# A change to a kernel

A Trainium2 kernel in Tile for eight cores. Each change is traced through the code before it is run; then its result is given, and at the end why.

## The inputs

From the reference program:

~~~python
D_MODEL = 1024
BATCH = 1
SEQ = 512
DEPTH = 1
GLA_HEADS = 4
GLA_DK = D_MODEL // 8
GLA_DV = D_MODEL // 4
GLA_GATE_RANK = 16
GLA_TAU = 16.0
GLA_CHUNK = 64
GLA_K_WIDTH = GLA_HEADS * GLA_DK
GLA_V_WIDTH = GLA_HEADS * GLA_DV
ATT_GROUPS = ((128, 1), (512, 4), (2048, 16))
ATT_HEADS_PER_GROUP = 8
ATT_HEAD_DIM = 64
ATT_BLOCK = 128
ROT_DIM = ATT_HEAD_DIM // 4
ROPE_THETA = 500000.0
ATT_QKV_WIDTH = len(ATT_GROUPS) * ATT_HEADS_PER_GROUP * ATT_HEAD_DIM
ATT_OUT_WIDTH = ATT_HEADS_PER_GROUP * ATT_HEAD_DIM
IN_SPLIT_SIZES = (GLA_K_WIDTH, GLA_K_WIDTH, GLA_V_WIDTH, GLA_V_WIDTH, GLA_GATE_RANK,
                  ATT_QKV_WIDTH, ATT_QKV_WIDTH, ATT_QKV_WIDTH, D_MODEL, D_MODEL)
IN_WIDTH = sum(IN_SPLIT_SIZES)
N_EXPERTS = 32
TOP_K = 4
EXPERT_FF = D_MODEL
SWIGLU_LIMIT = 7.0
SWIGLU_ALPHA = 1.702
MOE_BLOCK = 128
EPS = 1e-5
kernel_name = 'hybrid_gla_dilated_attn_moe'
_drawn_inputs = setup_float32
def setup_float32(seed: int = 0) -> dict:
    key = jax.random.key(0)
    ks = jax.random.split(key, 17)
    def nrm(k, shape, scale):
        return jax.random.normal(k, shape, jnp.float32) * scale
    return {
        'x': nrm(ks[0], (BATCH, SEQ, D_MODEL), 1.0),
        'norm_mix_g': 1.0 + nrm(ks[1], (DEPTH, D_MODEL), 0.02),
        'w_in': nrm(ks[2], (DEPTH, D_MODEL, IN_WIDTH), D_MODEL ** -0.5),
        'gla_gate_up': nrm(ks[3], (DEPTH, GLA_GATE_RANK, GLA_K_WIDTH), GLA_GATE_RANK ** -0.5),
        'gla_gate_bias': nrm(ks[4], (DEPTH, GLA_K_WIDTH), 0.1),
        'gla_norm_g': 1.0 + nrm(ks[5], (DEPTH, GLA_DV), 0.02),
        'w_branch_gla': nrm(ks[6], (DEPTH, GLA_V_WIDTH, D_MODEL), GLA_V_WIDTH ** -0.5),
        'w_branch_att': nrm(ks[7], (DEPTH, ATT_OUT_WIDTH, D_MODEL), ATT_OUT_WIDTH ** -0.5),
        'w_mix_out': nrm(ks[8], (DEPTH, D_MODEL, D_MODEL), D_MODEL ** -0.5),
        'norm_ffn_g': 1.0 + nrm(ks[9], (DEPTH, D_MODEL), 0.02),
        'router_w': nrm(ks[10], (DEPTH, D_MODEL, N_EXPERTS), D_MODEL ** -0.5),
        'router_b': nrm(ks[11], (DEPTH, N_EXPERTS), 0.01),
        'expert_w_gate_up': nrm(ks[12], (DEPTH, N_EXPERTS, D_MODEL, 2 * EXPERT_FF), D_MODEL ** -0.5),
        'expert_b_gate_up': nrm(ks[13], (DEPTH, N_EXPERTS, 2 * EXPERT_FF), 0.01),
        'expert_w_down': nrm(ks[14], (DEPTH, N_EXPERTS, EXPERT_FF, D_MODEL), EXPERT_FF ** -0.5),
        'expert_b_down': nrm(ks[15], (DEPTH, N_EXPERTS, D_MODEL), 0.01),
        'norm_final_g': 1.0 + nrm(ks[16], (D_MODEL,), 0.02),
    }
def setup_float32(seed=0):
    import zlib
    import numpy as np
    out = dict(_drawn_inputs(seed))
    spreads = {}
    factors = {'expert_b_gate_up': 8.0, 'expert_b_down': 8.0, 'norm_final_g': 2.859}
    for name, (base, spread) in spreads.items():
        noise = np.random.default_rng([zlib.crc32(name.encode()), seed]).standard_normal(out[name].shape)
        drawn = base * np.exp(spread * noise) if base else spread * noise
        out[name] = jnp.asarray(drawn.astype(out[name].dtype))
    for name, factor in factors.items():
        out[name] = (out[name] * factor).astype(out[name].dtype)
    return out
def setup_inputs():
    return {k: jnp.asarray(v).astype(jnp.bfloat16) for k, v in setup_float32(0).items()}
~~~

## The kernel

This version passes the check below.

~~~python
import numpy as np
import ml_dtypes
from concourse import mybir
import concourse.bass as bass
BF = mybir.dt.bfloat16
F32 = mybir.dt.float32
FH = mybir.dt.float16
A = mybir.AluOpType
AF = mybir.ActivationFunctionType
RG = [list(range(8))]
EPS = 1e-5
CAP = 96
ALLC = ("core_a", "core_b", "hbm")
def input_shard_spec():
    return {
        "gla_gate_up": (None, None, ("core_a", "core_b")),
        "gla_gate_bias": (None, ("core_a", "core_b")),
        "gla_norm_g": (None, "hbm"),
        "w_branch_gla": (None, None, ALLC),
        "w_branch_att": (None, None, ALLC),
        "w_mix_out": (None, ALLC, None),
        "expert_w_gate_up": (None, ALLC, None, None),
        "expert_b_gate_up": (None, ALLC, None),
        "expert_w_down": (None, ALLC, None, None),
    }
def _tables():
    bf = ml_dtypes.bfloat16
    ident = np.eye(128, dtype=np.float32)
    ii = np.arange(128)
    NEG = -1e30
    q, k = ii[:, None], ii[None, :]
    g0 = np.concatenate([np.where(k >= q, 0.0, NEG), np.where(k <= q, 0.0, NEG)], 1)
    def dil(d):
        off = np.where((q - k) % d == 0, 0.0, NEG)
        dg = np.where(((q - k) % d == 0) & (k <= q), 0.0, NEG)
        return np.concatenate([off, off, off, dg], 1)
    masks = np.concatenate([g0, dil(4), dil(16)], 1)
    j, i = ii[:, None], ii[None, :]
    glam = ((j // 64 == i // 64) & (j <= i)).astype(np.float32)
    ustrict = (j < i).astype(np.float32)
    rot = np.zeros((128, 128), np.float32)
    for h in range(2):
        for m in range(8):
            rot[h * 64 + m + 8, h * 64 + m] = 1
            rot[h * 64 + m, h * 64 + m + 8] = 1
    cb = np.concatenate([rot, glam, ustrict, masks], 1).astype(bf)
    ident = ident.astype(bf)
    inv = 500000.0 ** (-np.arange(8, dtype=np.float32) * (2.0 / 16))
    ang = (np.arange(512, dtype=np.float32)[:, None] * inv[None, :]).astype(np.float32)
    c, s = np.cos(ang).T, np.sin(ang).T
    C = np.ones((64, 512), np.float32)
    S = np.zeros((64, 512), np.float32)
    C[0:8] = c
    C[8:16] = c
    S[0:8] = -s
    S[8:16] = s
    ct = np.tile(C, (2, 1)).astype(np.float16)
    st = np.tile(S, (2, 1)).astype(np.float32)
    return ident, cb, ct, st
def kernel(tc, ins, outs):
    nc = tc.nc
    out = outs[0]
    id_np, cb_np, ct_np, st_np = _tables()
    id_d = nc.inline_tensor(id_np, name="id_tab")
    cb_d = nc.inline_tensor(cb_np, name="cb_tab")
    ct_d = nc.inline_tensor(ct_np, name="ct_tab")
    st_d = nc.inline_tensor(st_np, name="st_tab")
    pid = nc.sync.partition_id()
    hid = pid // 2
    oth = nc.s_assert_within(pid + 1 - 2 * (pid - 2 * hid), 0, 7)
    w_in = ins["w_in"]
    def dma(o, i):
        return nc.sync.dma_start(out=o, in_=i)
    def tt(o, a, b, op, eng=None):
        return (eng or nc.vector).tensor_tensor(out=o, in0=a, in1=b, op=op)
    def ts(o, i, s1, op0, s2=None, op1=None, eng=None):
        kw = {} if op1 is None else dict(op1=op1)
        return (eng or nc.vector).tensor_scalar(out=o, in0=i, scalar1=s1, scalar2=s2, op0=op0, **kw)
    def stt(o, a, s, b, op0, op1, **kw):
        return nc.vector.scalar_tensor_tensor(out=o, in0=a, scalar=s, in1=b, op0=op0, op1=op1, **kw)
    def act(o, i, f, **kw):
        return nc.scalar.activation(out=o, in_=i, func=f, **kw)
    def mm(o, l, r, st, sp, **kw):
        return nc.tensor.matmul(o, lhsT=l, rhs=r, start=st, stop=sp, **kw)
    def exch(out_, in_, **kw):
        with tc.collective(replica_groups=RG, shared_outs=[out_], sems=1) as cc:
            (s,) = cc.sems
            inc = cc.remote_dma_broadcast_einops(out_, in_, remote_sem=s, **kw)
            return cc.wait_inc(s, inc, acquire=[out_]).ins
    import contextlib
    es = contextlib.ExitStack()
    with es:
        cst = es.enter_context(tc.sbuf_pool(name="cst", bufs=1))
        wp = es.enter_context(tc.sbuf_pool(name="wp", bufs=3))
        pe_cm = tc.sbuf_pool(name="pe", bufs=1)
        pe = pe_cm.__enter__()
        psa = es.enter_context(tc.psum_pool(name="psa", bufs=4))
        pool = [psa]
        def ps(shape=(128, 512), dt=F32):
            return pool[0].tile(list(shape), dt, tag="ps", name="ps")
        def bank(tag, bufs, esz):
            n = 2048 if tag == "t2" else {"b8": 8192, "b4": 4096, "t1": 1024}[tag]
            def f(shape, dt, name):
                return cst.tile(shape, dt, tag=tag, bufs=bufs, name=name)
            return f
        b8 = bank("b8", 2, 0)
        b4 = bank("b4", 4, 0)
        t2 = bank("t2", 5, 0)
        t1 = bank("t1", 3, 0)
        ones = cst.tile([128, 128], BF, name="ones")
        nc.vector.memset(ones[:], 1.0)
        xT = pe.tile([128, 8, 512], FH, name="xT")
        rmask = pe.tile([128, 512], BF, name="rmask")
        nc.vector.memset(rmask[:], 1.0)
        nc.vector.memset(rmask[:].rearrange("p (c i) -> p c i", i=64)[:, :, 0:1], 0.0)
        def warm(rhs, n):
            p = ps()
            for i in range(n):
                mm(p[:, 0:rhs.shape[-1]], ones[:], rhs, True, True)
        ident = cst.tile([128, 128], BF, name="ident")
        dma(ident[:], id_d[:])
        x_sb = pe.tile([128, 4, 1024], BF, name="x_sb", offset=0)
        for b in range(4):
            dma(x_sb[:, b, :], ins["x"][0, b * 128:(b + 1) * 128, :])
        vr = pe.tile([26, 128], BF, name="vr")
        dma(vr[0:8, :], ins["norm_mix_g"][0].rearrange("(k p) -> k p", p=128))
        dma(vr[8:16, :], ins["norm_ffn_g"][0].rearrange("(k p) -> k p", p=128))
        dma(vr[16:24, :], ins["norm_final_g"].rearrange("(k p) -> k p", p=128))
        dma(vr[24:25, :], ins["gla_gate_bias"][0:1, :])
        dma(vr[25:26, :], ins["gla_norm_g"][0:1, :])
        c128 = pid * 128
        c64 = pid * 64
        def wload(dst, off, n):
            dma(dst, w_in[0, :, bass.ds(off, n)].rearrange("(k p) n -> p k n", p=128))
        R1 = 16384
        wV = pe.tile([128, 8, 464], BF, name="wV", offset=R1)
        wA = [pe.tile([128, 8, 128], BF, name="wA%d" % i, offset=R1 + 7424 + 2048 * i) for i in range(8)]
        R2 = R1 + 7424 + 16384
        wload(wA[0][:, :, 0:64], c64 + 3088, 64)
        wload(wA[0][:, :, 64:128], c64 + 3600, 64)
        wload(wV[:, :, 448:464], 3072, 16)
        wload(wV[:, :, 192:320], c128 + 1024, 128)
        wload(wV[:, :, 320:448], oth * 128 + 1024, 128)
        for g in range(3):
            wload(wV[:, :, g * 64:(g + 1) * 64], c64 + (6160 + g * 512), 64)
        wload(wA[1][:, :, 0:64], c64 + 4624, 64)
        wload(wA[1][:, :, 64:128], c64 + 5136, 64)
        cb = cst.tile([128, 128], BF, name="ustr")
        rg = pe.tile([128, 256], BF, name="rg")
        dma(rg[:], cb_d[:, 0:256])
        rot, glam = rg[:, 0:128], rg[:, 128:256]
        ct = pe.tile([128, 512], FH, name="ct", offset=R2 + 2048)
        dma(ct[:], ct_d[:])
        st = pe.tile([128, 512], F32, name="st", offset=R2)
        dma(st[:], st_d[:])
        wload(wA[2][:, :, 0:64], c64 + 4112, 64)
        wload(wA[2][:, :, 64:128], c64 + 5648, 64)
        gup = pe.tile([16, 128], BF, name="gup")
        dma(gup[:], ins["gla_gate_up"][0])
        wload(wA[3][:], hid * 128, 128)
        wload(wA[4][:], hid * 128 + 512, 128)
        masks = pe.tile([128, 1280], BF, name="masks")
        dma(masks[:], cb_d[:, 384:384 + 1280])
        mslice = lambda g, n: masks[:, {0: 256, 1: 768, 2: 1280}[g] - n:{0: 256, 1: 768, 2: 1280}[g]]
        wload(wA[5][:], c128 + 2048, 128)
        wload(wA[6][:], c128 + 7696, 128)
        wload(wA[7][:], c128 + 8720, 128)
        xo = pe.tile([64, 1024], BF, name="xo")
        dma(xo[:], ins["x"][0, bass.ds(c64, 64), :])
        wbg = t2([128, 8, 128], BF, "wbg")
        dma(wbg[:], ins["w_branch_gla"][0].rearrange("(s p) n -> p s n", p=128))
        wba = t2([64, 8, 128], BF, "wba")
        dma(wba[:], ins["w_branch_att"][0].rearrange("(s p) n -> p s n", p=64))
        wmix = t2([128, 1024], BF, "wmix")
        dma(wmix[:], ins["w_mix_out"][0])
        ustr = cb
        dma(ustr[:], cb_d[:, 256:384])
        rw_b = cst.tile([128, 8, 32], BF, name="rw_b")
        dma(rw_b[:], ins["router_w"][0].rearrange("(k p) n -> p k n", p=128))
        rb_b = cst.tile([64, 32], BF, name="rb_b")
        dma(rb_b[:], ins["router_b"][0:1, :].broadcast_to([64, 32]))
        bdn = cst.tile([32, 1024], BF, name="bdn")
        dma(bdn[:], ins["expert_b_down"][0])
        br = pe.tile([32, 256], BF, name="br")
        dma(br[:], ins["expert_b_gate_up"][0].rearrange("e (t n) -> (e t) n", n=256))
        def wsrc(e, i):
            return ins["expert_w_gate_up"][0, e, :, i * 1024:(i + 1) * 1024] if i < 2 else ins["expert_w_down"][0, e]
        def wtile(pool_, e, i, gate=None):
            t = pool_.tile([128, 8, 1024], BF, tag="w", name="w")
            src = wsrc(e, i)
            for q in range(4):
                if gate is not None:
                    with tc.issue_after(gate):
                        nc.gpsimd.tensor_copy(t[0:1, 2 * q, 0:1], ident[0:1, 0:1])
                dma(t[:, 2 * q:2 * q + 2], src[q * 256:(q + 1) * 256].rearrange("(k p) n -> p k n", p=128))
            return t
        wt = {}
        order = [(e, i) for e in range(4) for i in range(3)]
        for e, i in order[:3]:
            wt[e, i] = wtile(wp, e, i)
        identh = cst.tile([128, 128], FH, name="identh")
        mh1 = cst.tile([128, 1], F32, name="mh1")
        nc.vector.memset(mh1[:], -0.5)
        epst = cst.tile([128, 1], F32, name="epst")
        nc.vector.memset(epst[:], EPS)
        nc.scalar.preload_act_table_set("natural_log_exp_and_others")
        ssq = cst.tile([128, 4], F32, name="ssq")
        rss, xss, pts = [], [None] * 4, [None] * 4
        def x_sq(b):
            junk = pe.tile([128, 1024], BF, name="junk%d" % b, offset=12288 + 2048 * (b % 2))
            if b == 0:
                stt(junk[:], x_sb[:, b, :], 1.0, x_sb[:, b, :], A.mult, A.mult, accum_out=ssq[:, b:b + 1])
            else:
                act(junk[:], x_sb[:, b, :], AF.Square, accum_out=ssq[:, b:b + 1])
        def x_ts(b):
            rs = cst.tile([128, 1], F32, name="rs", bufs=4)
            ts(rs[:], ssq[:, b:b + 1], 1.0 / 1024, A.mult, EPS, A.add)
            nc.gpsimd.tensor_tensor(out=rs[:], in0=rs[:], in1=mh1[:], op=A.pow)
            rss.append(rs)
        def x_xs(b):
            xs = pe.tile([128, 1024], FH, name="xs%d" % b, offset=8192 + 2048 * (b % 2))
            ts(xs[:], x_sb[:, b, :], rss[b][:, 0:1], A.mult)
            p = ps(shape=(128, 1024), dt=FH)
            for k in range(8):
                nc.tensor.transpose(p[:, k * 128:(k + 1) * 128], xs[:, k * 128:(k + 1) * 128], identh[:])
            pts[b] = p
        def x_ev(b):
            pv = pts[b][:].rearrange("p (k j) -> p k j", k=8)
            tt(xT[:, 0:5, b * 128:(b + 1) * 128], pv[:, 0:5, :], gmix[:, 0:5].unsqueeze(2).broadcast_to([128, 5, 128]), A.mult)
            for k in range(5, 8):
                act(xT[:, k, b * 128:(b + 1) * 128], pv[:, k, :], AF.Copy, scale=gmix[:, k:k + 1])
        ET = mybir.EngineType
        with tc.manual_schedule(engines={ET.PE, ET.DVE, ET.Activation}):
            warm(rmask[:], 14)
            nc.vector.tensor_copy(identh[:], ident[:])
            for b in range(4):
                x_sq(b)
            p = ps(dt=BF)
            nc.tensor.transpose(p[:, 0:26], vr[:], ident[0:26, 0:26])
            vec = cst.tile([128, 26], F32, name="vec")
            gmix, gffn, gfin, gbias, gng = vec[:, 0:8], vec[:, 8:16], vec[:, 16:24], vec[:, 24:25], vec[:, 25:26]
            x_ts(0)
            x_ts(1)
            x_xs(0)
            nc.vector.tensor_copy(vec[:], p[:, 0:26])
            warm(rmask[:], 2)
            x_xs(1)
            x_ts(2)
            x_ev(0)
            warm(rmask[:], 2)
            x_xs(2)
            x_ts(3)
            x_ev(1)
            warm(rmask[:], 3)
            x_xs(3)
            x_ev(2)
            warm(rmask[:], 4)
            x_ev(3)
        def proj(t):
            p = ps()
            for k in range(8):
                mm(p[:], wA[t][:, k, :], xT[:, k, :], k == 0, k == 7)
            return p
        roped = [None] * 3
        lows = [None] * 3
        def rope_tile(t):
            p = proj(t)
            raw = pe.tile([128, 512], FH, name="raw%d" % t, offset=R2 + 3072 + 1024 * (t % 2))
            nc.scalar.copy(raw[:], p[:])
            p2 = ps()
            mm(p2[:], rot, raw[:], True, True)
            o = pe.tile([128, 512], FH, name="ro%d" % t)
            ta = pe.tile([128, 512], FH, name="ta")
            tt(o[:], raw[:], ct[:], A.mult, eng=nc.gpsimd)
            tt(ta[:], p2[:], st[:], A.mult)
            tt(o[:], o[:], ta[:], A.add)
            lo = pe.tile([64, 512], FH, name="lo%d" % t)
            nc.scalar.copy(lo[:], o[64:128, :])
            roped[t], lows[t] = o, lo
        rope_tile(0)
        avt = pe.tile([128, 4, 192], FH, name="avt")
        gvt = pe.tile([128, 4, 256], FH, name="gvt")
        glt = pe.tile([128, 4, 16], FH, name="glt")
        for b in range(4):
            p = ps()
            for k in range(8):
                mm(p[:, 0:464], xT[:, k, b * 128:(b + 1) * 128], wV[:, k, :], k == 0, k == 7)
            nc.vector.tensor_copy(glt[:, b, :], p[:, 448:464])
            nc.scalar.copy(avt[:, b, :], p[:, 0:192])
            nc.scalar.copy(gvt[:, b, :], p[:, 192:448])
        p = ps(dt=FH)
        for b in range(4):
            nc.tensor.transpose(p[0:16, b * 128:(b + 1) * 128], glt[:, b, :], identh[:])
        glrT = pe.tile([16, 512], FH, name="glrT", offset=12288)
        nc.vector.tensor_copy(glrT[:], p[0:16, :])
        zp = ps()
        mm(zp[:], gup[:], glrT[:], True, True)
        s32 = lambda name, i: pe.tile([128, 512], F32, name=name, offset=2048 * i)
        za, zm, bcs, e1, e2 = s32("za", 0), s32("zm", 1), s32("bcs", 2), s32("e1", 3), s32("e2", 4)
        act(za[:], zp[:], AF.Abs, bias=gbias)
        act(za[:], za[:], AF.Exp, scale=-1.0)
        act(za[:], za[:], AF.Ln, bias=1.0)
        ts(zm[:], zp[:], gbias, A.add, 0.0, A.min)
        tt(zm[:], zm[:], za[:], A.subtract)
        nc.vector.tensor_tensor_scan(out=bcs[:], data0=rmask[:], data1=zm[:], initial=0.0, op0=A.mult, op1=A.add)
        lnb = cst.tile([128, 1], F32, name="lnb")
        nc.vector.memset(lnb[:], float(np.log(128.0 ** -0.5)))
        dec = pe.tile([128, 8], F32, name="dec")
        act(e2[:], bcs[:], AF.Exp, scale=-1.0 / 16)
        act(dec[:], bcs[:].rearrange("p (c i) -> p c i", i=64)[:, :, 63], AF.Exp, scale=1.0 / 16)
        act(e1[:], bcs[:], AF.Exp, scale=1.0 / 16, bias=lnb[:, 0:1])
        rope_tile(1)
        rope_tile(2)
        qT = [roped[0][0:64, :], lows[0][:], roped[2][0:64, :]]
        kT = [roped[1][0:64, :], lows[1][:], lows[2][:]]
        qe = pe.tile([128, 512], BF, name="qe")
        ke = pe.tile([128, 512], BF, name="ke")
        kd = pe.tile([128, 512], BF, name="kd")
        ysa = t1([64, 512], FH, "ysa")
        oh = []
        def gla_k():
            p = proj(4)
            tt(ke[:], p[:], e2[:], A.mult)
            tt(kd[:].rearrange("p (c i) -> p c i", i=64), ke[:].rearrange("p (c i) -> p c i", i=64),
               dec[:].unsqueeze(2).broadcast_to([128, 8, 64]), A.mult)
            p = proj(3)
            tt(qe[:], p[:], e1[:], A.mult)
        def gla_state():
            p = ps(dt=BF)
            for b in range(4):
                nc.tensor.transpose(p[:, b * 128:(b + 1) * 128], kd[:, b * 128:(b + 1) * 128], ident[:])
            kdt = pe.tile([128, 4, 128], BF, name="kdt")
            nc.scalar.copy(kdt[:].rearrange("p b n -> p (b n)"), p[:])
            atp = ps()
            for b in range(4):
                s = slice(b * 128, (b + 1) * 128)
                mm(atp[:, s], ke[:, s], qe[:, s], True, True)
            at = pe.tile([128, 512], BF, name="at")
            tt(at[:].rearrange("p (b i) -> p b i", b=4), atp[:].rearrange("p (b i) -> p b i", b=4),
               glam.unsqueeze(1).broadcast_to([128, 4, 128]), A.mult)
            sprev = None
            up = [None, None]
            stb = pe.tile([128, 7, 256], BF, name="stb", offset=12288)
            for n in range(7):
                h0 = (n % 2) * 64
                if n % 4 < 2:
                    up[n % 2] = ps()
                pn = up[n % 2][:, (n % 4) // 2 * 256:(n % 4) // 2 * 256 + 256]
                mm(pn, kdt[h0:h0 + 64, n // 2, :], gvt[h0:h0 + 64, n // 2, :], True, True)
                stf = pe.tile([128, 256], F32, name="stf", bufs=2)
                if n == 0:
                    nc.vector.tensor_copy(stf[:], pn)
                else:
                    stt(stf[:], sprev[:], dec[:, n:n + 1], pn, A.mult, A.add)
                sprev = stf
                nc.gpsimd.tensor_copy(stb[:, n, :], stf[:])
            for half in range(2):
                p = ps()
                vs = slice(half * 128, half * 128 + 128)
                for b in range(4):
                    mm(p[:, b * 128:(b + 1) * 128], gvt[:, b, vs], at[:, b * 128:(b + 1) * 128], True, False, skip_group_check=True)
                    for n in (2 * b, 2 * b + 1):
                        if n > 0:
                            mm(p[:, n * 64:(n + 1) * 64], stb[:, n - 1, vs], qe[:, n * 64:(n + 1) * 64], False, n == 2 * b + 1, skip_group_check=True)
                oh.append(p)
        def sigm(o, z, tmp):
            ts(tmp, z, -80.0, A.max)
            act(tmp, tmp, AF.Exp, scale=-1.0)
            act(tmp, tmp, AF.Ln, bias=1.0)
            act(o, tmp, AF.Exp, scale=-1.0)
        s32b = lambda name: pe.tile([128, 512], F32, name=name, offset={"gz": R1 + 7424 + 6144, "gs": R1 + 7424 + 8192, "rsd": R2, "gt": R2 + 3072}[name])
        gs, gz = s32b("gs"), s32b("gz")
        def gla_gr():
            p = proj(5)
            ts(gz[:], p[:], gng, A.mult)
            sigm(gs[:], p[:], gs[:])
            tt(gz[:], gz[:], gs[:], A.mult)
        def gla_out():
            ssp = ps()
            for half in (1, 0):
                sq = pe.tile([128, 512], BF, name="sq%d" % half, offset=R1 + 5120 + 1024 * half)
                act(sq[:], oh[half][:], AF.Square)
                mm(ssp[:], ones[:], sq[:], half == 1, half == 0)
            rsd = s32b("rsd")
            act(rsd[:], ssp[:], AF.Ln, scale=1.0 / 256, bias=epst[:, 0:1])
            act(rsd[:], rsd[:], AF.Exp, scale=-0.5)
            tt(gz[:], gz[:], oh[0][:], A.mult)
            ysg = pe.tile([128, 512], FH, name="ysg")
            tt(ysg[:], gz[:], rsd[:], A.mult)
            yg_all = b8([128, 8, 512], FH, "yg_all")
            exch(yg_all[:], ysg[:], repeat="R p f -> S p R f")
            return yg_all
        def att(qb):
            nks = [min(qb + 1, 2), qb + 1, qb + 1]
            nblk = sum(nks)
            tot = nblk * 128
            parts = [[0, 1], [2]] if nblk > 8 else [[0, 1, 2]]
            mx = pe.tile([128, 8], F32, name="mx", bufs=2)
            pr = pe.tile([128, 1280], FH, name="pr%d" % qb, offset=R1 + 2560 * (qb % 2))
            done = []
            base = 0
            for pi, gs_ in enumerate(parts):
                sc = pool[0].tile([128, 1024], F32, tag="sc", bufs=2, name="sc")
                segs = []
                off = 0
                for g in gs_:
                    n = nks[g] * 128
                    a = off
                    while a < off + n:
                        e_ = min((a // 512 + 1) * 512, off + n)
                        segs.append((g, a, e_, a - off, n))
                        a = e_
                    off += n
                for g, a, e_, o, n in segs:
                    mm(sc[:, a:e_], ident[:], mslice(g, n)[:, o:o + e_ - a], a % 512 == 0, False, skip_group_check=True)
                for g, a, e_, o, n in segs:
                    k0 = (qb + 1) * 128 - n + o
                    mm(sc[:, a:e_], qT[g][:, qb * 128:(qb + 1) * 128], kT[g][:, k0:k0 + e_ - a], False, True, skip_group_check=True)
                nc.vector.tensor_reduce(out=mx[:, 4 * pi:4 * pi + 1], in_=sc[:, 0:off], axis=mybir.AxisListType.X, op=A.max)
                done.append((sc, off, base))
                base += off
            if len(parts) > 1:
                tt(mx[:, 0:1], mx[:, 0:1], mx[:, 4:5], A.max)
            ts(mx[:, 1:2], mx[:, 0:1], -0.125, A.mult)
            for pi, (sc, n, o) in enumerate(done):
                act(pr[:, o:o + n], sc[:, 0:n], AF.Exp, scale=0.125, bias=mx[:, 1:2], accum_out=mx[:, 2 + 3 * pi:3 + 3 * pi])
            if len(parts) > 1:
                tt(mx[:, 2:3], mx[:, 2:3], mx[:, 5:6], A.add)
            nc.vector.reciprocal(mx[:, 3:4], mx[:, 2:3])
            ts(pr[:, 0:tot], pr[:, 0:tot], mx[:, 3:4], A.mult)
            prT = pe.tile([128, 10, 128], FH, name="prT%d" % qb, offset=R1 + 7424 + 2560 * (qb % 2))
            for s0 in range(0, nblk, 5):
                m = min(5, nblk - s0)
                p = ps(shape=(128, 1024), dt=FH)
                for i in range(m):
                    nc.tensor.transpose(p[:, i * 128:(i + 1) * 128], pr[:, (s0 + i) * 128:(s0 + i + 1) * 128], identh[:])
                cp = nc.vector.tensor_copy if s0 else nc.scalar.copy
                cp(prT[:, s0:s0 + m, :].rearrange("p a b -> p (a b)"), p[:, 0:m * 128])
            blk = 0
            otp = ps()
            for g in range(3):
                for kb in range(qb + 1 - nks[g], qb + 1):
                    mm(otp[0:64, 0:128], avt[:, kb, g * 64:(g + 1) * 64], prT[:, blk, :], blk == 0, blk == nblk - 1)
                    blk += 1
            nc.scalar.copy(ysa[:, qb * 128:(qb + 1) * 128], otp[0:64, 0:128])
        sgs = []
        def gates():
            for t in (6, 7):
                p = proj(t)
                z = cst.tile([128, 512], FH, name="sg%d" % t)
                zt = s32b("gt")
                sigm(z[:], p[:], zt[:])
                sgs.append(z)
        gla_k()
        gla_gr()
        gla_state()
        att(3)
        att(2)
        yg_all = gla_out()
        gates()
        att(1)
        att(0)
        ya_all = b8([64, 8, 512], FH, "ya_all")
        m1 = exch(ya_all[:], ysa[:], repeat="R p f -> S p R f")
        p = ps(dt=BF)
        for k in range(8):
            nc.tensor.transpose(p[:, k * 64:(k + 1) * 64], xo[:, k * 128:(k + 1) * 128], ident[0:64, 0:64])
        xoT = t1([128, 512], BF, "xoT")
        nc.scalar.copy(xoT[:], p[:])
        p = ps(dt=BF)
        for two in range(2):
            nc.tensor.transpose(p[:, two * 32:two * 32 + 32], br[:, bass.ds(two, 128, step=2)], ident[0:32, 0:32])
        bgu = cst.tile([128, 2, 4, 8], F32, name="bgu")
        nc.vector.tensor_copy(bgu[:].rearrange("p a b c -> p (a b c)"), p[:, 0:64])
        rw = cst.tile([128, 8, 32], F32, name="rw")
        tt(rw[:], rw_b[:], gffn.unsqueeze(2).broadcast_to([128, 8, 32]), A.mult, eng=nc.gpsimd)
        rbf = cst.tile([64, 32], F32, name="rbf")
        nc.gpsimd.tensor_copy(rbf[:], rb_b[:])
        pe_cm.__exit__(None, None, None)
        wp2 = es.enter_context(tc.sbuf_pool(name="wp2", bufs=5, reuse_waits="tile"))
        wt[order[3]] = wtile(wp2, *order[3])
        wt[order[4]] = wtile(wp2, *order[4], gate=m1)
        pg = ps()
        for s in range(8):
            mm(pg[:], wbg[:, s, :], yg_all[:, s, :], s == 0, s == 7)
        mg = t2([128, 512], F32, "mg")
        tt(mg[:], pg[:], sgs[0][:], A.mult)
        pat = ps()
        for s in range(8):
            mm(pat[:], wba[:, s, :], ya_all[:, s, :], s == 0, s == 7)
        mgb = t1([128, 512], BF, "mgb")
        mga = cst.tile([128, 512], F32, name="mga")
        tt(mga[:], pat[:], sgs[1][:], A.mult)
        tt(mgb[:], mg[:], mga[:], A.add)
        rcv2 = []
        for hf in range(2):
            snd2 = b4([128, 8, 4, 64], BF, "snd2")
            for d in range(4):
                dt = hf * 4 + d
                p = ps()
                mm(p[:], wmix[:, dt * 128:(dt + 1) * 128], mgb[:], True, True)
                src = p[:].rearrange("p (r j) -> p r j", r=8)
                if dt % 2:
                    nc.vector.tensor_copy(snd2[:, :, d, :], src)
                else:
                    nc.scalar.copy(snd2[:, :, d, :], src)
            r_ = b4([128, 8, 256], BF, "rcv2")
            m2 = exch(r_[:], snd2[:].rearrange("p r d j -> p r (d j)"), rearrange="R p S f -> S p R f")
            rcv2.append(r_)
        warm(snd2[:].rearrange("p r d j -> p (r d j)")[:, 0:512], 4)
        wt[order[5]] = wtile(wp2, *order[5], gate=m2)
        hT = cst.tile([128, 512], F32, name="hT")
        hnTb = t1([128, 512], FH, "hnTb")
        sp_ = ps()
        lp = ps()
        for hf in range(2):
            s_ = slice(hf * 256, hf * 256 + 256)
            hp = ps()
            mm(hp[:, 0:256], ident[:], xoT[:, s_], True, False)
            for s in range(8):
                mm(hp[:, 0:256], ident[:], rcv2[hf][:, s, :], False, s == 7)
            nc.vector.tensor_copy(hT[:, s_], hp[:, 0:256])
            sq2 = cst.tile([128, 256], BF, name="sq2", bufs=2)
            act(sq2[:], hT[:, s_], AF.Square)
            nc.vector.tensor_copy(hnTb[:, s_], hT[:, s_])
            for k in range(4):
                mm(sp_[0:64, 0:1], sq2[:, k * 64:(k + 1) * 64], ones[:, 0:1], hf == 0 and k == 0, hf == 1 and k == 3)
            for k in range(4):
                kk = hf * 4 + k
                mm(lp[0:64, 0:32], hT[:, kk * 64:(kk + 1) * 64], rw[:, kk, :], kk == 0, kk == 7)
        def rstd_of(sp, nm_):
            r = cst.tile([64, 1], F32, name=nm_)
            ts(r[:], sp[0:64, 0:1], 1.0 / 1024, A.mult, EPS, A.add)
            nc.gpsimd.tensor_tensor(out=r[:], in0=r[:], in1=mh1[0:64, :], op=A.pow)
            return r
        r2 = rstd_of(sp_, "r2")
        p = ps(shape=(128, 1024), dt=FH)
        for k in range(8):
            nc.tensor.transpose(p[0:64, k * 128:(k + 1) * 128], hnTb[:, k * 64:(k + 1) * 64], identh[:])
        hnk = t2([64, 1024], FH, "hnk")
        act(hnk[:], p[0:64, :], AF.Copy, scale=r2[:, 0:1])
        lg = cst.tile([64, 32], F32, name="lg")
        stt(lg[:], lp[0:64, 0:32], r2[:, 0:1], rbf[:], A.mult, A.add)
        mx8 = cst.tile([64, 8], F32, name="mx8")
        nc.vector.max(out=mx8[:], in_=lg[:])
        nm = cst.tile([64, 1], F32, name="nm")
        ts(nm[:], mx8[:, 0:1], -1.0, A.mult)
        gex = cst.tile([64, 32], F32, name="gex")
        act(gex[:], lg[:], AF.Exp, bias=nm[:, 0:1])
        gsum = cst.tile([64, 2], F32, name="gsum")
        nc.vector.memset(mx8[:, 4:8], 3.0e38)
        lg2 = cst.tile([64, 32], F32, name="lg2")
        nc.vector.match_replace(out=lg2[:], in_to_replace=mx8[:], in_values=lg[:], imm_value=-3.0e38)
        msk = cst.tile([64, 32], F32, name="msk")
        tt(msk[:], lg2[:], lg[:], A.not_equal)
        stt(gex[:], gex[:], 1.0, msk[:], A.mult, A.mult, accum_out=gsum[:, 0:1])
        nc.vector.reciprocal(gsum[:, 1:2], gsum[:, 0:1])
        gd = cst.tile([64, 32], F32, name="gd")
        ts(gd[:], gex[:], gsum[:, 1:2], A.mult)
        ga = cst.tile([128, 4, 4], F32, name="ga")
        exch(ga[:], gd[:], rearrange="R (j p) (S e) -> S (R p) j e", sizes=dict(j=4, p=16))
        warm(hnTb[:], 16)
        hn_all = cst.tile([128, 4, 1024], FH, name="hn_all")
        m3 = exch(hn_all[:], hnk[:], repeat="R (j p) f -> S (R p) j f", sizes=dict(j=4, p=16))
        for n_ in range(6, 8):
            wt[order[n_]] = wtile(wp2, *order[n_], gate=m3)
        gdb = cst.tile([64, 32], BF, name="gdb")
        nc.vector.tensor_copy(gdb[:], gd[:])
        p = ps(dt=BF)
        nc.tensor.transpose(p[0:32, 0:64], gdb[:], ident[0:64, 0:64])
        gdT = cst.tile([32, 64], BF, name="gdT")
        nc.vector.tensor_copy(gdT[:], p[0:32, 0:64])
        pqs = [pool[0].tile([128, 1024], F32, tag="sc", bufs=2, name="pq%d" % i) for i in range(2)]
        for t_ in pqs:
            nc.vector.memset(t_[:], 0.0)
        for n_ in range(8, 12):
            wt[order[n_]] = wtile(wp if n_ < 11 else wp2, *order[n_])
        mk = cst.tile([128, 16], BF, name="mk")
        gav = ga[:].rearrange("p j e -> p (j e)")
        ts(mk[:], gav, 0.0, A.is_gt)
        pp = ps()
        mm(pp[:, 0:16], ustr[:], mk[:], True, False, skip_group_check=True)
        for sh in (1, 2, 3):
            mm(pp[:, 4 * sh:16], ones[:], mk[:, 0:16 - 4 * sh], False, False, skip_group_check=True)
        pos = cst.tile([128, 16], F32, name="pos")
        ts(pos[:], mk[:], -10000.0, A.mult, 10000.0, A.add)
        tt(pos[:], pos[:], pp[:, 0:16], A.add)
        for j in range(4):
            mm(pp[:, 16:20], ones[:], mk[:, 4 * j:4 * j + 4], False, j == 3, skip_group_check=True)
        cnt = cst.tile([1, 4], mybir.dt.int32, name="cnt")
        ts(cnt[:], pp[0:1, 16:20], 1.0, A.max, float(CAP), A.min)
        iot = cst.tile([128, CAP], FH, name="iot")
        nc.gpsimd.iota(iot[:], pattern=[[1, CAP]], base=0, channel_multiplier=0, allow_small_or_imprecise_dtypes=True)
        P = cst.tile([128, 4, 4, CAP], FH, name="P")
        for e in range(4):
            for j in range(4):
                ts(P[:, j, e, :], iot[:], pos[:, j * 4 + e:j * 4 + e + 1], A.is_equal)
        xg = b8([128, 8, 4, CAP], BF, "xg")
        for eh in range(2):
            for k in range(8):
                p = ps()
                for j in range(4):
                    mm(p[:, 0:2 * CAP], hn_all[:, j, k * 128:(k + 1) * 128], P[:, j, 2 * eh:2 * eh + 2, :].rearrange("p e s -> p (e s)"), j == 0, j == 3)
                o = xg[:, k, 2 * eh:2 * eh + 2, :].rearrange("p e s -> p (e s)")
                if k % 2:
                    ts(o, p[:, 0:2 * CAP], gffn[:, k:k + 1], A.mult)
                else:
                    act(o, p[:, 0:2 * CAP], AF.Copy, scale=gffn[:, k:k + 1])
        srs = [nc.tensor.shape_register(e) for e in range(4)]
        regs = [nc.tensor.value_load(cnt[0:1, e:e + 1], min_val=1, max_val=CAP) for e in range(4)]
        nc.tensor.move_shape(srs, [((1, regs[e]), (1, 1), (1, 1), (1, 1)) for e in range(4)])
        PT = [t2([CAP, 2, 512], FH, "PT") for _ in range(2)]
        ysb = b8([CAP, 4, 1024], BF, "ysb")
        def pgt(e):
            pgm = cst.tile([128, 4, CAP], FH, name="pgm", bufs=2)
            for j in range(4):
                c = j * 4 + e
                ts(pgm[:, j, :], iot[:], pos[:, c:c + 1], A.is_equal, gav[:, c:c + 1], A.mult)
            p = ps(dt=FH)
            for j in range(4):
                nc.tensor.transpose(p[0:CAP, j * 128:(j + 1) * 128], pgm[:, j, :], identh[:])
            nc.scalar.copy(PT[e // 2][:, e % 2, :], p[0:CAP, :])
        def gate_up(e):
            aT = []
            for q in range(2):
                pq = pqs[q]
                for two in (0, 1):
                    for f in range(4):
                        ft = q * 4 + f
                        for k in range(8):
                            mm(pq[:, two * 512 + f * CAP:two * 512 + (f + 1) * CAP].shape_from_register(srs[e]), wt[e, q][:, k, bass.ds(f * 256 + two, 128, step=2)], xg[:, k, e, :].shape_from_register(srs[e]), k == 0, k == 7)
                pgu = [pq[:, 0:512], pq[:, 512:1024]]
                m_ = lambda name, bufs: cst.tile([128, 4, CAP], FH if name != "ub" else BF, name=name, tag=name, bufs=bufs)
                pv = lambda p: p[:, 0:4 * CAP].rearrange("p (f s) -> p f s", f=4)
                bb = lambda two: bgu[:, two, e, q * 4:q * 4 + 4].unsqueeze(2).broadcast_to([128, 4, CAP])
                gb = cst.tile([128, 4, CAP], F32, name="gb", bufs=1)
                tt(gb[:], pv(pgu[0]), bb(0), A.add)
                ts(gb[:], gb[:], 7.0, A.min)
                gl = m_("gl", 2)
                act(gl[:], gb[:], AF.Sigmoid, scale=1.702)
                ub = cst.tile([128, 4, CAP], F32, name="ub", bufs=1)
                tt(ub[:], pv(pgu[1]), bb(1), A.add)
                ts(ub[:], ub[:], 7.0, A.min, -7.0, A.max)
                a_ = m_("aT", 4)
                tt(gb[:], gb[:], gl[:], A.mult)
                stt(a_[:], ub[:], 1.0, gb[:], A.add, A.mult)
                aT.append(a_)
            return aT
        def down(e, aT):
            for hh in range(2):
                p = ps()
                for f in range(8):
                    mm(p[0:CAP, :], aT[f // 4][:, f % 4, :], wt[e, 2][:, f, hh * 512:(hh + 1) * 512], f == 0, f == 7)
                cp = nc.scalar.copy if hh else nc.vector.tensor_copy
                cp(ysb[:, e, hh * 512:(hh + 1) * 512], p[0:CAP, :])
        prev = None
        for e in range(4):
            cur = gate_up(e)
            pgt(e)
            if prev is not None:
                down(e - 1, prev)
            prev = cur
        down(3, prev)
        rcv4 = []
        for hf in range(2):
            snd4 = b4([128, 8, 4, 64], BF, "snd4")
            for d in range(4):
                k = hf * 4 + d
                p = ps()
                for e in range(4):
                    mm(p[:], ysb[:, e, k * 128:(k + 1) * 128], PT[e // 2][:, e % 2, :], e == 0, e == 3)
                src = p[:].rearrange("p (j r q) -> p j r q", j=4, r=8)
                dst = snd4[:, :, d, :].rearrange("p r (j q) -> p j r q", j=4)
                if k % 2:
                    nc.vector.tensor_copy(dst, src)
                else:
                    nc.scalar.copy(dst, src)
            r_ = b4([128, 8, 256], BF, "rcv4")
            exch(r_[:], snd4[:].rearrange("p r d j -> p r (d j)"), rearrange="R p S f -> S p R f")
            rcv4.append(r_)
        h2b = t1([128, 512], BF, "h2b")
        sp4 = ps()
        for hf in range(2):
            s_ = slice(hf * 256, hf * 256 + 256)
            fp = ps()
            for k in range(4):
                kk = hf * 4 + k
                mm(fp[:, k * 64:(k + 1) * 64], bdn[:, kk * 128:(kk + 1) * 128], gdT[:], k == 0, False, skip_group_check=True)
            for s in range(8):
                mm(fp[:, 0:256], ident[:], rcv4[hf][:, s, :], False, s == 7, skip_group_check=True)
            h2 = cst.tile([128, 256], F32, name="h2", bufs=1)
            tt(h2[:], fp[:, 0:256], hT[:, s_], A.add)
            sq4 = cst.tile([128, 256], BF, name="sq2", bufs=2)
            act(sq4[:], h2[:], AF.Square)
            v3 = lambda ap: ap.rearrange("p (k j) -> p k j", k=4)
            tt(v3(h2b[:, s_]), v3(h2[:]), gfin[:, hf * 4:hf * 4 + 4].unsqueeze(2).broadcast_to([128, 4, 64]), A.mult)
            for k in range(4):
                mm(sp4[0:64, 0:1], sq4[:, k * 64:(k + 1) * 64], ones[:, 0:1], hf == 0 and k == 0, hf == 1 and k == 3)
        r4 = rstd_of(sp4, "r4")
        p = ps(shape=(128, 1024), dt=BF)
        for k in range(8):
            nc.tensor.transpose(p[0:64, k * 128:(k + 1) * 128], h2b[:, k * 64:(k + 1) * 64], ident[:])
        ob = t2([64, 1024], BF, "ob")
        for hf in range(2):
            s_ = slice(hf * 512, hf * 512 + 512)
            if hf:
                ts(ob[:, s_], p[0:64, s_], r4[:, 0:1], A.mult)
            else:
                act(ob[:, s_], p[0:64, s_], AF.Copy, scale=r4[:, 0:1])
            oall = b4([128, 4, 512], BF, "oall")
            exch(oall[:], ob[:, s_], repeat="R (j p) f -> S (R p) j f", sizes=dict(j=4, p=16))
            for j in range(4):
                eng = nc.sync if j % 2 else nc.scalar
                eng.dma_start(out=out[0].rearrange("(r j p) f -> j r p f", r=8, j=4)[j, :, :, s_], in_=oall[:, j, :])
~~~

## The check

Each version is built for the chip and then run in the instruction-level simulator with its race detector on. The run must end, and the outputs must be finite and agree with the reference within bounds. A version can fail by a data race, a semaphore race, a deadlock, NaN or inf, wrong values, a read of memory that it has not written, or a refusal by the build. The simulator fills memory that was never written with NaN and refuses most reads of bytes that still belong to an earlier tile. Tile gives a tile its slot at its first write; tiles of one tag take their slots in the order in which the code first writes them, while other ready work may be reordered; a deadlock over slots is found when the kernel is built.

## Change 1, to the kernel above

~~~diff
--- before.py
+++ after.py
@@ -488,13 +488,13 @@
         pat = ps()
         for s in range(8):
             mm(pat[:], wba[:, s, :], ya_all[:, s, :], s == 0, s == 7)
-        mgb = t1([128, 512], BF, "mgb")
+        mgb = t1([128, 512], FH, "mgb")
         mga = cst.tile([128, 512], F32, name="mga")
         tt(mga[:], pat[:], sgs[1][:], A.mult)
         tt(mgb[:], mg[:], mga[:], A.add)
         rcv2 = []
         for hf in range(2):
-            snd2 = b4([128, 8, 4, 64], BF, "snd2")
+            snd2 = b4([128, 8, 4, 64], FH, "snd2")
             for d in range(4):
                 dt = hf * 4 + d
                 p = ps()
@@ -504,7 +504,7 @@
                     nc.vector.tensor_copy(snd2[:, :, d, :], src)
                 else:
                     nc.scalar.copy(snd2[:, :, d, :], src)
-            r_ = b4([128, 8, 256], BF, "rcv2")
+            r_ = b4([128, 8, 256], FH, "rcv2")
             m2 = exch(r_[:], snd2[:].rearrange("p r d j -> p r (d j)"), rearrange="R p S f -> S p R f")
             rcv2.append(r_)
         warm(snd2[:].rearrange("p r d j -> p (r d j)")[:, 0:512], 4)
@@ -518,7 +518,7 @@
             hp = ps()
             mm(hp[:, 0:256], ident[:], xoT[:, s_], True, False)
             for s in range(8):
-                mm(hp[:, 0:256], ident[:], rcv2[hf][:, s, :], False, s == 7)
+                mm(hp[:, 0:256], identh[:], rcv2[hf][:, s, :], False, s == 7)
             nc.vector.tensor_copy(hT[:, s_], hp[:, 0:256])
             sq2 = cst.tile([128, 256], BF, name="sq2", bufs=2)
             act(sq2[:], hT[:, s_], AF.Square)
@@ -589,6 +589,14 @@
             mm(pp[:, 16:20], ones[:], mk[:, 4 * j:4 * j + 4], False, j == 3, skip_group_check=True)
         cnt = cst.tile([1, 4], mybir.dt.int32, name="cnt")
         ts(cnt[:], pp[0:1, 16:20], 1.0, A.max, float(CAP), A.min)
+        thr = cst.tile([1, 4, 5], F32, name="thr")
+        for i in range(5):
+            ts(thr[:, :, i], pp[0:1, 16:20], float(CAP * (i + 1)), A.is_gt)
+        npf = cst.tile([1, 5], F32, name="npf")
+        nc.vector.tensor_reduce(out=npf[:, 0:4], in_=thr[:], op=A.add, axis=mybir.AxisListType.X)
+        nc.vector.tensor_reduce(out=npf[:, 4:5], in_=npf[:, 0:4], op=A.add, axis=mybir.AxisListType.X)
+        npi = cst.tile([1, 5], mybir.dt.int32, name="npi")
+        nc.vector.tensor_copy(npi[:], npf[:])
         iot = cst.tile([128, CAP], FH, name="iot")
         nc.gpsimd.iota(iot[:], pattern=[[1, CAP]], base=0, channel_multiplier=0, allow_small_or_imprecise_dtypes=True)
         P = cst.tile([128, 4, 4, CAP], FH, name="P")
@@ -609,9 +617,10 @@
         srs = [nc.tensor.shape_register(e) for e in range(4)]
         regs = [nc.tensor.value_load(cnt[0:1, e:e + 1], min_val=1, max_val=CAP) for e in range(4)]
         nc.tensor.move_shape(srs, [((1, regs[e]), (1, 1), (1, 1), (1, 1)) for e in range(4)])
+        nps = [nc.values_load(npi[0:1, i:i + 1], min_val=0, max_val=20) for i in range(5)]
         PT = [t2([CAP, 2, 512], FH, "PT") for _ in range(2)]
         ysb = b8([CAP, 4, 1024], BF, "ysb")
-        def pgt(e):
+        def pgt(e, dst=None):
             pgm = cst.tile([128, 4, CAP], FH, name="pgm", bufs=2)
             for j in range(4):
                 c = j * 4 + e
@@ -619,16 +628,19 @@
             p = ps(dt=FH)
             for j in range(4):
                 nc.tensor.transpose(p[0:CAP, j * 128:(j + 1) * 128], pgm[:, j, :], identh[:])
-            nc.scalar.copy(PT[e // 2][:, e % 2, :], p[0:CAP, :])
-        def gate_up(e):
+            nc.scalar.copy(PT[e // 2][:, e % 2, :] if dst is None else dst, p[0:CAP, :])
+        def gate_up(e, w=None, xs_=None):
             aT = []
+            dyn = (lambda ap: ap.shape_from_register(srs[e])) if w is None else (lambda ap: ap)
+            w = w or [wt[e, 0], wt[e, 1]]
+            xs_ = xg[:, :, e, :] if xs_ is None else xs_
             for q in range(2):
                 pq = pqs[q]
                 for two in (0, 1):
                     for f in range(4):
                         ft = q * 4 + f
                         for k in range(8):
-                            mm(pq[:, two * 512 + f * CAP:two * 512 + (f + 1) * CAP].shape_from_register(srs[e]), wt[e, q][:, k, bass.ds(f * 256 + two, 128, step=2)], xg[:, k, e, :].shape_from_register(srs[e]), k == 0, k == 7)
+                            mm(dyn(pq[:, two * 512 + f * CAP:two * 512 + (f + 1) * CAP]), w[q][:, k, bass.ds(f * 256 + two, 128, step=2)], dyn(xs_[:, k, :]), k == 0, k == 7)
                 pgu = [pq[:, 0:512], pq[:, 512:1024]]
                 m_ = lambda name, bufs: cst.tile([128, 4, CAP], FH if name != "ub" else BF, name=name, tag=name, bufs=bufs)
                 pv = lambda p: p[:, 0:4 * CAP].rearrange("p (f s) -> p f s", f=4)
@@ -646,13 +658,15 @@
                 stt(a_[:], ub[:], 1.0, gb[:], A.add, A.mult)
                 aT.append(a_)
             return aT
-        def down(e, aT):
+        def down(e, aT, w=None, dst=None):
+            w = w or wt[e, 2]
+            dst = ysb[:, e, :] if dst is None else dst
             for hh in range(2):
                 p = ps()
                 for f in range(8):
-                    mm(p[0:CAP, :], aT[f // 4][:, f % 4, :], wt[e, 2][:, f, hh * 512:(hh + 1) * 512], f == 0, f == 7)
+                    mm(p[0:CAP, :], aT[f // 4][:, f % 4, :], w[:, f, hh * 512:(hh + 1) * 512], f == 0, f == 7)
                 cp = nc.scalar.copy if hh else nc.vector.tensor_copy
-                cp(ysb[:, e, hh * 512:(hh + 1) * 512], p[0:CAP, :])
+                cp(dst[:, hh * 512:(hh + 1) * 512], p[0:CAP, :])
         prev = None
         for e in range(4):
             cur = gate_up(e)
@@ -661,6 +675,32 @@
                 down(e - 1, prev)
             prev = cur
         down(3, prev)
+        acc = b8([128, 8, 512], BF, "acc")
+        nc.vector.memset(acc[:], 0.0)
+        with tc.If(nps[4] > 0):
+            for e in range(4):
+                with tc.For_i(0, nps[e], 1):
+                    pe_ = pos[:].rearrange("p (j e) -> p j e", e=4)[:, :, e]
+                    ts(pe_, pe_, -float(CAP), A.add)
+                    w = [wtile(wp, e, i) for i in range(3)]
+                    Pf = cst.tile([128, 4, CAP], FH, name="pgm", bufs=2)
+                    for j in range(4):
+                        ts(Pf[:, j, :], iot[:], pos[:, j * 4 + e:j * 4 + e + 1], A.is_equal)
+                    xf = t2([128, 8, CAP], BF, "xf")
+                    for k in range(8):
+                        p = ps()
+                        for j in range(4):
+                            mm(p[:, 0:CAP], hn_all[:, j, k * 128:(k + 1) * 128], Pf[:, j, :], j == 0, j == 3)
+                        ts(xf[:, k, :], p[:, 0:CAP], gffn[:, k:k + 1], A.mult)
+                    a_ = gate_up(e, w, xf)
+                    PTf = t1([CAP, 512], FH, "PTf")
+                    pgt(e, PTf[:])
+                    yf = t2([CAP, 1024], BF, "yf")
+                    down(e, a_, w[2], yf[:])
+                    for k in range(8):
+                        p = ps()
+                        mm(p[:], yf[:, k * 128:(k + 1) * 128], PTf[:], True, True)
+                        tt(acc[:, k, :], acc[:, k, :], p[:], A.add)
         rcv4 = []
         for hf in range(2):
             snd4 = b4([128, 8, 4, 64], BF, "snd4")
@@ -671,10 +711,7 @@
                     mm(p[:], ysb[:, e, k * 128:(k + 1) * 128], PT[e // 2][:, e % 2, :], e == 0, e == 3)
                 src = p[:].rearrange("p (j r q) -> p j r q", j=4, r=8)
                 dst = snd4[:, :, d, :].rearrange("p r (j q) -> p j r q", j=4)
-                if k % 2:
-                    nc.vector.tensor_copy(dst, src)
-                else:
-                    nc.scalar.copy(dst, src)
+                tt(dst, src, acc[:, k, :].rearrange("p (j r q) -> p j r q", j=4, r=8), A.add)
             r_ = b4([128, 8, 256], BF, "rcv4")
             exch(r_[:], snd4[:].rearrange("p r d j -> p r (d j)"), rearrange="R p S f -> S p R f")
             rcv4.append(r_)
~~~

### Trace

1. The diff, hunk by hunk.
 - `mgb`, `snd2`, `rcv2` go from BF to FH, two bytes each, on tags t1 and b4. The reduction matmul takes `identh`.
 - New cst tiles `thr` [1,4,5] F32, `npf` [1,5] F32 and `npi` [1,5] int32 are filled from `pp[0:1, 16:20]`.
 - `nps`: five values loaded from `npi`.
 - `pgt`, `gate_up` and `down` gain optional operands with the old ones as defaults.
 - `acc` (tag b8) is zeroed. A `tc.If` holds four `For_i` loops that use wp, "pgm", t2 (`xf`, `yf`), t1 (`PTf`), "ps" and `pqs`, and decrement `pos` in place.
 - The `snd4` evacuation becomes a vector add of PSUM and `acc`.

2. FH change. `mm(p[:], wmix[...], mgb[:])` is BF by FH, a mix the kernel already runs in `wbg` by `yg_all`. `snd2` keeps 8·4·64·2 = 4096 bytes and `rcv2` 8·256·2 = 4096, so b4 is unchanged. Sender and receiver of the exchange are both FH. `identh` is written in the manual schedule by `tensor_copy(identh[:], ident[:])`. In `hp` the first matmul is BF by BF and the next eight FH by FH, all into fp32 PSUM with one start. Fp16 range holds values of this size, with more mantissa than before.

3. Counts. `ts(thr[:, :, i], pp[0:1, 16:20], ...)` writes 4 strided fp32 values for i = 0..4, against thresholds 96, 192, 288, 384, 480. With 512 tokens the pass count beyond the first is at most 5, so five thresholds suffice. The first reduce takes [1,4,5] to [1,4], the second takes [1,4] to [1,1]; all columns of `npf` are written before the copy to `npi`. The sum is at most 20, the stated `max_val`. `pp` columns 16:20 are complete after the j == 3 matmul, and `cnt` reads the same bytes.

4. SBUF space: is there room for three more cst tiles? Bytes per partition, padded to 32. Banks: b8 16384, b4 16384, t2 10240, t1 3072, sum 46080. Other cst tiles up to `identh`: ones, ident, ustr 768; rw_b 512; rb_b 64; bdn 2048; identh 256: 3648. mh1, epst, ssq 96; rs 128; vec 128; lnb 32: 4032. sg6, sg7 2048; bgu 256; rw 1024; rbf 128; mga, hT 4096; sq2 1024: 12608. Router tiles r2, mx8, nm, gsum 128; lg, gex, lg2, msk, gd 640; ga 64: 13440. hn_all 8192; gdb, gdT 192; mk, pos, cnt 128; iot 192; P 3072: 25216. pgm 1536; gl 1536; aT 3072; gb, ub 3072; h2 1024; r4 32: 35488. With the banks 81568. wp 49152 and wp2 81920 bring 212640. Added: thr 96, npf 32, npi 32, so 212800. Against about 208 KiB that leaves very little. The Trainium skill's SBUF page gives the usable size as about 208 KiB, so it fits narrowly by this count; the margin is a real uncertainty.

5. b8 slots. Order: `yg_all`, `ya_all`, `xg`, `ysb`, `acc`. `acc` needs the slot of `xg` while `ysb` lives. Does anything read `xg` after the memset? The loop calls `gate_up(e, w, xf)`, so `xs_` is `xf` and `xg[:, :, e, :]` is not evaluated. The last reader is `gate_up(3)`, before `acc`'s first write. No cycle.

6. t2 slots, 5. `PT[0]` and `PT[1]` hold two to the end; `wbg`, `wba`, `wmix`, `mg`, `hnk` are dead by then, leaving three for `xf` (1536 B) and `yf` (2048 B). The four traced bodies use two each, with the earlier ones finished. t1, 3 slots: `hnTb`'s predecessors are dead; `PTf` is 1024 B. Later `h2b` and `ob` find free slots.

7. wp slots, 3. Earlier holders are order[8..10] = (2,2), (3,0), (3,1), last read in `down(2)` and `gate_up(3)`, both before the If. Each loop body takes exactly three and reads all three. "pgm" has 2: `Pf`, then `pgm` in `pgt`. aT has 4, two per body; `down(3, prev)` precedes the loop.

8. Arithmetic in the loop. First trip: a token at pos 100 becomes 4 and matches `iot`; pos 50 becomes -46 and matches nothing; an unselected 10000-range value is 9904. Fifth trip: -480 leaves at least 9520. The main `pgt(e)` reads of `pos` come earlier in program order, so the in-place write is a tracked WAR. Would a zero-trip loop that ran once do harm? `Pf` and `PTf` would be zero, adding zero to `acc`, so no.

9. Loop matmuls. `dyn` is identity, so every one of 96 columns per f is written; f = 3 ends at column 384 inside one bank, with `two` choosing the bank. Groups run one after another, so each k == 0 start clears no open sum. `yf[:, k*128...]` [96,128] by `PTf` [96,512] fills one bank. The `ps` requests are sequential over 4 slots.

10. Defaults. `w = w or wt[e, 2]` with a tile asks for its truth value; an ordinary object is true, and the lines defining it are left out. `dst[:, hh*512...]` works for both the `ysb` slice and `yf[:]`.

11. The new add: `tt(dst, src, acc[:, k, :].rearrange(...), A.add)`. One PSUM input, one SBUF input: legal by the PSUM page's one-PSUM-input rule. `dst` has free strides j 16, r 256, q 1. Is that too many dimensions? The Trainium skill's DVE operand page lists `s3s3d3_tt` as three 3-D patterns, and its SBUF page takes partitions as a separate channel count, so three free dimensions fit. `acc` is written by the memset whether or not the branch is taken, so no NaN arises. The removed ScalarE copies leave no needed wait: dependencies follow the tiles.

12. Control flow. Every engine receives the trip counts from `npi`, and cores may take different branches, but no `exch` lies inside the If; the slower core simply arrives later. Tile's back edge drains and places a barrier before semaphore resets. Register pressure of five values per engine beside PE's shape registers cannot be settled from the printed lines.

13. Weighing. No race, missing write or slot cycle was found. The riskiest new access is the unconditional read of `acc`, closed by `nc.vector.memset(acc[:], 0.0)` outside the If. The leading remaining risk is a build refusal, from the few spare bytes or registers in the dynamic loops. The forecast is that it passes.

Verdict before the run: it passes the check (chance of passing: 70 in 100).

### Result

The version deadlocked.

~~~text
concourse.bass_interp.DeadlockException: Deadlock detected!
Tile xf_2083 (needed by I-2049, BassTileConditionalBlock from kernel.py::680) is waiting for a slot of tag 't2' of pool 'cst' (bufs=5); only 2 of that tag's slots are held (by PT_1320, PT_1321), but this control-flow block can't start until as many are free as its body uses.
If the tiles on a line above must be live at the same time, raise bufs= for their tag or give some of them another tag.
Core 0, ins I-3208, InstMatmult from kernel.py::84 deadlocked waiting for instruction I-2915, InstMatmult from kernel.py::84 to start in instruction I-3208
Core 0, ins I-3208, InstMatmult from kernel.py::84 deadlocked waiting for instruction I-2626, InstMatmult from kernel.py::84 to start in instruction I-3208
Core 0, ins I-3210, InstMatmult from kernel.py::84 deadlocked waiting for instruction I-2915, InstMatmult from concourse/kernels/
~~~

## Trying a fix

The block I-2049 waits for `t2` slots, of which `PT_1320` and `PT_1321` hold two. The Python loop over `e` traces `xf` and `yf` four times, eight `t2` tiles, although each body uses only two. Three of five slots are free, yet the message says this is fewer than the body uses; likely the count is of tiles, capped at `bufs`, hence five. Both `PT` tiles are read by the `snd4` matmuls, whose `ps` tiles take their slots after the block's own, so neither side can move. The change's two `t2` calls set this off. The I-3208 and I-3210 lines follow from it; the last is cut. One repair is a tag with no slot held across the block. `b4` is such a tag: `snd2` and `rcv2` are finished, `snd4` comes later. The other tags from which the body requests tiles, `t1` included, have no outside holder.

~~~diff
--- before.py
+++ after.py
@@ -687,5 +687,5 @@
                     for j in range(4):
                         ts(Pf[:, j, :], iot[:], pos[:, j * 4 + e:j * 4 + e + 1], A.is_equal)
-                    xf = t2([128, 8, CAP], BF, "xf")
+                    xf = b4([128, 8, CAP], BF, "xf")
                     for k in range(8):
                         p = ps()
@@ -696,5 +696,5 @@
                     PTf = t1([CAP, 512], FH, "PTf")
                     pgt(e, PTf[:])
-                    yf = t2([CAP, 1024], BF, "yf")
+                    yf = b4([CAP, 1024], BF, "yf")
                     down(e, a_, w[2], yf[:])
                     for k in range(8):
~~~

All four `b4` slots are free when the block starts, even if it asks for the whole tag, and `xf` (1536 bytes) and `yf` (2048) fit slots of 4096, so the SBUF total does not change. The `PT` tiles stay on `t2` undisturbed. New is that `rcv4`, a remote destination, may reuse a slot of the block; its tracked release should order that. A fault in the dynamic loops that the deadlock hid remains the larger risk. Chance of passing: 72 in 100.

The patched version passed the check.

The run confirms that `xf` and `yf` on `b4` clear the slot deadlock. It was not run on a chip and does not establish how the block counts its demand. The patch cures the fault and keeps the whole change. Raising `bufs` of `t2` is no way out: if the demand is the tiles capped at `bufs`, eight tiles beside the two `PT` tiles need 10 slots, and five more slots take 10240 bytes, against the very little that step 4 leaves. That the PE lines follow from the slot wait is likely, not shown.

## Why change 1 failed

The deciding rule is in the message: a control-flow block starts once its body's slots are free, so its demand is formed for the whole `tc.If`. Before the change no If stood here. Each `t2` tile waited separately for its own slot, and nothing that held one needed a later block to finish. The raw number of requests is not the demand: the patched version passes with eight `b4` requests over four slots.

On a chip. The build stops while the instructions are being ordered, so no program exists and nothing reaches a chip.

The trace in hindsight. Step 6 had the right pieces and joined them wrongly. Its "The four traced bodies use two each, with the earlier ones finished" is true of the bodies, but the step took one body's two tiles as all that must be free, as in straight-line code, where each tile waits for its own slot. Tile schedules everything inside an If as one discrete unit, so the demand had to be formed at `with tc.If(nps[4] > 0):`.

Step 7 counted one body's weights, "pgm" and aT in the same way, and step 6 one body's `PTf`; the block requests twelve `w` tiles, eight each of "pgm" and aT, and four `PTf`. None of their slots is held across the If, and the patched version passes with these requests unchanged. Step 13's "No race, missing write or slot cycle was found" carried step 6's error forward.

The two risks ranked there, spare bytes and loop registers, are not faults: the patched version keeps `thr`, `npf`, `npi` and the dynamic loops.

When a change puts tile requests inside a Tile If with nested loops, count each tag's requests over the whole If, up to `bufs`, and compare them with `bufs` minus the tiles that are written before the block and read after it.
